# A change to a kernel

A Trainium2 kernel in raw Bass. Each change is traced through the code before it is run; then its result is given, and at the end why.

## The inputs

From the reference program:

~~~python
D_MODEL = 1024
BATCH = 1
SEQ = 1024
DEPTH = 2
CHUNK = 64
Q_BLOCK = 128
RMS_EPS = 1e-6
ROPE_BASE = 10000.0
RET_HEADS = 8
RET_QK_DIM = D_MODEL // RET_HEADS
RET_V_DIM = 2 * RET_QK_DIM
RET_QK_WIDTH = RET_HEADS * RET_QK_DIM
RET_WIDTH = RET_HEADS * RET_V_DIM
RET_IN = 2 * RET_QK_WIDTH + 2 * RET_WIDTH
MLA_HEADS = 8
MLA_NOPE = 128
MLA_ROPE = 64
MLA_V = 128
MLA_WIDTH = MLA_HEADS * MLA_V
Q_LORA = 384
KV_LORA = 256
MLA_IN = Q_LORA + MLA_WIDTH
DEPTH_2 = 1
N_MIXERS = 2
D_FF = 4 * D_MODEL
EPS = 1e-6
GLA_HEADS = 4
GLA_DK = D_MODEL // 2
GLA_DV = D_MODEL
GLA_HEAD_K = GLA_DK // GLA_HEADS
GLA_HEAD_V = GLA_DV // GLA_HEADS
GLA_GATE_RANK = 16
GLA_GATE_NORM = 16.0
GLA_CHUNK = 64
GLA_IN = 2 * GLA_DK + 2 * GLA_DV + GLA_GATE_RANK
FOX_HEADS = 16
FOX_HEAD_DIM = D_MODEL // FOX_HEADS
FOX_BLOCK = 128
FOX_IN = 3 * D_MODEL + FOX_HEADS + D_MODEL
_drawn_inputs = setup_inputs
def setup_inputs(seed=0):
    out = dict(first_inputs(seed))
    for name, value in second_inputs(seed + 1).items():
        if name != "x":
            out[name + "_2"] = value
    return out
def setup_inputs(seed=0):
    import zlib
    import numpy as np
    out = dict(_drawn_inputs(seed))
    spreads = {}
    factors = {'g_kv': 3.085,
     'g_kv_lat': 2.745,
     'g_pre_b': 2.803,
     'g_q_lat': 4.146,
     'g_post_b': 4.077,
     'l0_b_gk_2': 3.667,
     'l0_g_onorm_2': 9.0,
     'l0_norm_ffn_2': 3.868}
    for name, (base, spread) in spreads.items():
        noise = np.random.default_rng([zlib.crc32(name.encode()), seed]).standard_normal(out[name].shape)
        drawn = base * np.exp(spread * noise) if base else spread * noise
        out[name] = __import__('jax').numpy.asarray(drawn.astype(out[name].dtype))
    for name, factor in factors.items():
        out[name] = (out[name] * factor).astype(out[name].dtype)
    return out
~~~

## The kernel

This version passes the check below. Parts that the changes do not touch are left out, as marked.

~~~python
import math
import collections
import functools
import itertools
from contextlib import ExitStack
import concourse.bass as bass
import numpy as np
from concourse import mybir
F32 = mybir.dt.float32
F32R = mybir.dt.float32r
BF16 = mybir.dt.bfloat16
U32 = mybir.dt.uint32
# ... lines 13 to 16 left out
P = 128
SEQ = 1024
DM = 1024
NT = SEQ // P
KT = DM // P
HALF = 512
# ... lines 23 to 25 left out
RV = 2 * RQK
RET_CHUNK = 64
RET_W = RET_HEADS * RV
MLA_HEADS = 8
NOPE, MROPE, MV = 128, 64, 128
Q_LORA, KV_LORA = 384, 256
GLA_HEADS = 4
# ... lines 33 to 39 stand in the diff
    out = {}
    out["identity"] = np.eye(P, dtype=f)
    def rotary(width):
        half = width // 2
        inv = (f(10000.0) ** (-np.arange(half, dtype=f) / f(half))).astype(f)
        ang = np.arange(SEQ, dtype=f)[:, None] * inv[None, :]
        lay = lambda a: np.ascontiguousarray(a.astype(f).reshape(NT, P, half).transpose(1, 0, 2))
        return lay(np.cos(ang)), lay(np.sin(ang))
    out["cos_ret"], out["sin_ret"] = rotary(RQK)
    out["cos_mla"], out["sin_mla"] = rotary(MROPE)
    log_g = np.log(1.0 - np.exp2(-5.0 - np.arange(RET_HEADS, dtype=np.float64)))
    pos = np.arange(P)
    m, c = pos[:, None], pos[None, :]
    sees = (m // RET_CHUNK) <= (c // RET_CHUNK)
    dec = np.where(sees[None], np.exp(log_g[:, None, None] * (np.abs(m - c) - (c + 1))[None]), 0.0) * RQK ** -0.5
    out["ret_decay"] = np.ascontiguousarray(dec.transpose(1, 0, 2).astype(f))
    out["ret_xi"] = np.exp(log_g[None, :] * (pos[:, None] + 1)).astype(f)
    out["ret_zeta"] = (np.exp(log_g[None, :] * (P - 1 - pos[:, None])) * RQK ** -0.5).astype(f)
# ... lines 58 to 86 left out
    return np.ascontiguousarray(np.concatenate([uk, uq], axis=0).transpose(2, 1, 0, 3))
# ... lines 88 to 98 left out
    return np.ascontiguousarray(np.concatenate([row_tiles(w_uv).reshape(P, 4, HALF), rotary_columns(w_uq)], axis=1))
def retention_and_latents(nc, place, x, x_cols, gain_in, w_wide, w_narrow, gated, w, gain, g_post, x_next, g_kv, g_pre, w_lat, w_gate, g_lat,
# ... lines 101 to 105 left out
    KB = 1024
    with ExitStack() as ctx:
        def bank(name):
            return ctx.enter_context(nc.psum_tensor(name, [P, HALF], F32))
        sems = []
        def sem(name):
            sems.append(ctx.enter_context(nc.semaphore(name)))
# ... lines 113 to 143 left out
        oS = place("ra_oS", [P, 2, RV], F32, 195 * KB + 512)
# ... lines 145 to 154 left out
        def cols(t):
            src = staging if t < 2 else late_cols
# ... lines 157 to 167 left out
        KW = RET_W // P
# ... lines 169 to 177 left out
        gl = place("wa_gl", [P, 2, KW, P], F32R, 112 * KB)
# ... lines 179 to 202 left out
        with ExitStack() as first:
            def early_bank(name):
                return first.enter_context(nc.psum_tensor("ra_" + name, [P, HALF], F32))
            qkv_ps = [early_bank("qkv_ps0"), early_bank("qkv_ps1")]
            gate_ps, g_first, qkT_ps, s_ps, o_ps, k_ps = (
# ... lines 208 to 212 left out
        T_ps = [bank("la_T_ps0"), bank("la_T_ps1")]
# ... lines 214 to 255 left out
        block = ctx.enter_context(nc.Block())
# ... lines 257 to 271 left out
        def row_upper(act, kt):
            src, arrived, count = row_place(kt)
            act.wait_ge(arrived, count)
            act.activation(wh[kt][:, :], src, ACT.Copy, scale=gain[:, kt % n_gain:kt % n_gain + 1]).then_inc(wh_done, 1)
# ... lines 276 to 296 left out
        def _(sp):
# ... lines 298 to 319 left out
            def store(s, h, odd, t):
                sp.wait_ge(G_done, s + 1)
# ... lines 322 to 365 left out
            def load_row(kt):
                dst, arrived, _ = row_place(kt)
# ... lines 368 to 394 left out
            for t in range(NT):
# ... lines 396 to 399 left out
                if t in (4, 5):
                    dst = (gin, gin1)[t - 4]
# ... lines 402 to 421 left out
        def _(sp):
# ... lines 423 to 434 left out
            def load_row(kt):
                sp.wait_ge(wl_done, {9: 6, 10: 7, 11: 8, 12: 9, 13: 10, 14: 11, 15: 12}[kt])
                dst, arrived, _ = row_place(kt)
# ... lines 438 to 503 left out
        def _(act):
# ... lines 505 to 511 left out
            def first_upper(kt, half):
                act.wait_ge(first_in[half][kt // 2], 16)
                act.activation(wide[0][:, kt, half * HALF:(half + 1) * HALF], first_raw(kt, half), ACT.Copy,
                               scale=gain_in[:, kt:kt + 1]).then_inc(inh_done, 1)
# ... lines 516 to 623 left out
        def _(act):
# ... lines 625 to 631 left out
            def square_y(t, slot, stored):
# ... lines 633 to 635 left out
                act.activation(y[:, slot, :], y_ps[slot][:, :, :].rearrange("p a n -> p (a n)"), ACT.Square,
                               accum_out=sy[:, slot:slot + 1]).then_inc(sy_done, 1)
            def square_x(t):
# ... lines 639 to 645 left out
                act.activation(x_ps[:, :, :].rearrange("p a n -> p (a n)"), staging[:, t % 2, :], ACT.Square,
                               accum_out=ss[:, t:t + 1]).then_inc(ss_done, 1)
# ... lines 648 to 1278 left out
def attention(place, sems, banks, kv, cq, spare, gains, w_head, silu_gate, con, ident, staging, gated):
    kvh, kvl = kv
    cqh, cql = cq
    SCALE = (NOPE + MROPE) ** -0.5
    FAR = -1e30
    H = MLA_HEADS
    KB = 1024
# ... lines 1286 to 1319 left out
    s_ps, T_ps, j_ps, v_ps = banks
# ... lines 1321 to 1330 left out
    def groups(i):
# ... lines 1332 to 1389 left out
    def scalar(act, meanwhile):
# ... lines 1391 to 1405 left out
        def project_upper(h, u, g, first=False):
            act.wait_ge(j_mm, 4 * h + g + 1)
            dst, scale = ((qh, SCALE), (kh, 1.0))[g // 2]
            act.activation(dst[:, u, g % 2 * HALF:(g % 2 + 1) * HALF], project_bank(g, first)[:, :], ACT.Copy,
                           scale=scale).then_inc(jh_done, 1)
        def transposed_upper(h, i):
            for g, k0, nk in groups(i):
# ... lines 1413 to 1415 left out
                act.activation(pth[:, k0:k0 + nk, i % 2 * P:(i % 2 + 1) * P],
                               T_ps[g % 2][:, 0:nk * P].rearrange("p (k n) -> p k n", n=P), ACT.Copy).then_inc(Th_done, 1)
        def exponential(h, i, older):
# ... lines 1419 to 1422 left out
            act.activation(prob[:, i % 2, 0:w], s_ps[i % 2][:, :, :].rearrange("p a n -> p (a n)")[:, 0:w], ACT.Exp,
                           bias=nmax[:, i % 2:i % 2 + 1], accum_out=rsum[:, i % 2:i % 2 + 1]).then_inc(exp_done, 1)
# ... lines 1425 to 1448 left out
        def r_copy(t):
# ... lines 1450 to 1452 left out
            act.activation(qr[:, t % 2, :], (j_ps, v_ps)[t % 2][:, :], ACT.Copy, scale=SCALE).then_inc(qr_done, 1)
# ... lines 1454 to 1483 left out
        at = slice(*((2, 5), (0, 2))[part])
# ... lines 1485 to 1495 left out
        at = slice(half * HALF, (half + 1) * HALF)
        eng.wait_ge(rh_done, 2 * h + half + 1)
        eng.tensor_tensor(rl[:, at], twice[:, at], rh[:, at].bitcast(F32), ALU.subtract).then_inc(rl_done, 1)
    def gpsimd(pool):
# ... lines 1500 to 1503 left out
        pool.memset(late[0:1, :], FAR).then_inc(mask_done, 1)
# ... lines 1505 to 1541 left out
    def vector(dve, meanwhile):
        def project_lower(h, u, g, first=False):
            dve.wait_ge(jh_done, 4 * h + g + 1)
            at, bank = slice(g % 2 * HALF, (g % 2 + 1) * HALF), project_bank(g, first)
# ... lines 1546 to 1548 left out
            else:
                dve.tensor_tensor(kl[:, u, at], bank[:, :], kh[:, u, at].bitcast(F32), ALU.subtract).then_inc(jl_done, 1)
# ... lines 1551 to 1606 left out
    def tensor(pe, meanwhile):
# ... lines 1608 to 1612 left out
        def project(h, g, first=False):
# ... lines 1614 to 1621 left out
            for k in ks:
                src = k - 2 if g < 2 else k
# ... lines 1624 to 1692 left out
        for t in range(NT):
# ... lines 1694 to 1706 left out
            for k in range(4):
                last = pe.transpose(T_ps[t % 2][:, k * P:(k + 1) * P], rot[:, t % 2, k * P:(k + 1) * P], ident[:])
# ... lines 1709 to 1712 left out
        pe.wait_ge(mask_done, 1)
# ... lines 1714 to 1717 left out
        transposes(H - 1, NT - 1, 2)
        meanwhile(pe, 1)
        values(H - 1, 3, 1)
# ... lines 1721 to 1731 stand in the diff
    k, v = GLA_HEADS * GK, GLA_HEADS * GV
    qk = [w[:, :, i * k:(i + 1) * k].reshape(KT, P, GLA_HEADS, GK) for i in range(2)]
    vr = [w[:, :, 2 * k + i * v:2 * k + (i + 1) * v].reshape(KT, P, GLA_HEADS, GV) for i in range(2)]
# ... lines 1735 to 1747 stand in the diff
    qkh = place("gl_qkh", [P, KT, 2 * GK], F32R, 136 * KB)
    qkl = place("gl_qkl", [P, KT, 2 * GK], F32R, 180 * KB)
    vrh = place("gl_vrh", [P, KT, 2 * GV], F32R, 80 * KB)
    vrl = place("gl_vrl", [P, KT, 2 * GV], F32R, 96 * KB)
# ... lines 1752 to 1755 left out
    bias = place("gl_bias", [P, GLA_HEADS], F32, 79 * KB + 768)
    up_raw = place("gl_up_raw", [LOW, GK], F32, 79 * KB + 256)
    up_high = place("gl_up_high", [LOW, GK], F32R, 197 * KB)
    up = place("gl_up", [LOW, GK], F32R, 197 * KB + 512)
    parts = place("gl_parts", [LOW, 2], F32, 198 * KB)
    low_high = place("gl_low_high", [LOW, SEQ], F32R, 112 * KB)
# ... lines 1762 to 1768 stand in the diff
    k = place("gl_k", [P, SEQ], F32, 188 * KB)
# ... lines 1770 to 1782 stand in the diff
    j_ps, vr_ps, l_ps, T_ps, o_ps, k_ps = banks
    def sem(name):
        return sems("gl_" + name)
# ... lines 1786 to 1788 left out
    (ones_set, low_w_high, low_w_done, low_mm, low_high_done, low_done, up_high_done, up_done, wh_done, wl_done, z_mm, mn_done, d_done, e_done, ln_done, la_done, b_done, sub_done, exp_done,
     mul_done, qk_mm, qk_copied, vr_mm, silu_done, score_mm, part_done, mask_done, attend_mm, R_done,
     o_copied, sq_done, mo_done, ro_done, G_done) = (sem(n) for n in (
        "ones_set low_w_high low_w_done low_mm low_high_done low_done up_high_done up_done wh_done wl_done z_mm mn_done d_done e_done ln_done la_done b_done sub_done exp_done "
        "mul_done qk_mm qk_copied vr_mm silu_done score_mm part_done mask_done attend_mm R_done "
        "o_copied sq_done mo_done ro_done G_done").split())
    H = GLA_HEADS
    LAST = H * NT
    PIECES = 6
    def before(h, t, n):
        return (h, t - n) if t >= n else (h - 1, t - n + NT)
    def gates_of(h, half):
# ... lines 1801 to 1806 stand in the diff
        if i < 2:
            return qkh, qkl, range(4 * i, 4 * i + 4), 2 * GK
        return vrh, vrl, range(2 * (i - 2), 2 * (i - 2) + 2), 2 * GV
# ... lines 1810 to 1814 left out
    def sync(sp, meanwhile):
        def load_piece(h, i):
            sp.wait_ge(wl_done, PIECES * h + i - 1)
            _, _, rows, _ = piece_rows(i)
            src = w_qk if i < 2 else w_vr
            sp.dma_start(raw[:, i % 2, :], src[ds(h, 1), :, rows[0]:rows[-1] + 1, :].rearrange("a p k n -> p (a k n)"))\
# ... lines 1821 to 1824 left out
        def store(s, h, t):
            sp.wait_ge(G_done, s + 1)
            sp.dma_start(gated[t * P:(t + 1) * P, ds(h * GV, GV)], sr[:, t, :]).then_inc(g_out[t], 16)
# ... lines 1828 to 1847 left out
    def sync_early(sp, t):
        if t == 0:
            for dst, src in ((up_raw, w_up[:, 0:GK]), (bias, b_gk), (mask, masks), (parts, which)):
                sp.dma_start(dst[:], src).then_inc(con_in, 16)
# ... lines 1852 to 1882 left out
    def scalar(act, meanwhile):
# ... lines 1884 to 1889 left out
        def log_gates(h, half=None):
            at, count = gates_of(h, half)
            act.wait_ge(d_done, count)
            act.activation(mn[:, 1, at], mn[:, 1, at], ACT.Exp).then_inc(e_done, 1)
            act.wait_ge(e_done, count)
# ... lines 1895 to 1901 stand in the diff
                           ACT.Exp, scale=INV_NORM).then_inc(exp_done, 1)
        def qk_copy(h, g):
            act.wait_ge(qk_mm, 4 * h + g + 1)
            dst, scale = ((q, GK ** -0.5), (k, 1.0))[g % 2]
            act.activation(dst[:, g // 2 * HALF:(g // 2 + 1) * HALF], j_ps[:, g % 2, :], ACT.Copy,
                           scale=scale).then_inc(qk_copied, 1)
        def evacuate(s, h, t, older):
# ... lines 1909 to 1911 left out
            act.activation(v[:, t % 4, :], vr_ps[t % 2][:, 0:GV], ACT.Copy)
            if older:
                act.wait_ge(g_out[t], 16 * h)
            act.activation(sr[:, t, :], vr_ps[t % 2][:, GV:], ACT.Silu).then_inc(silu_done, 1)
        def output(s, t, older):
            act.wait_ge(attend_mm, s + 1)
            if older or t >= 2:
# ... lines 1919 to 1925 stand in the diff
                evacuate(s, h, t, older)
                if older or t >= 3:
                    _, tt = before(h, t, 3)
# ... lines 1929 to 1966 left out
    def gpsimd_early(pool):
# ... lines 1968 to 1970 left out
        pool.memset(ones[:], 1.0).then_inc(ones_set, 1)
    def gpsimd(pool):
        def rms_o(s, t):
            pool.wait_ge(sq_done, s + 1)
# ... lines 1975 to 2009 left out
    def vector(dve, meanwhile):
# ... lines 2011 to 2017 left out
        def split_gates(h, only=None):
# ... lines 2019 to 2028 left out
        def sum_gates(h, half=None):
# ... lines 2030 to 2033 left out
            for t in (range(NT) if half is None else range(BT * half, BT * half + BT)):
                at = slice(t * P, (t + 1) * P)
                last = dve.tensor_tensor_scan(b[:, at], ones[:, :], mn[:, 0, at], 0.0, ALU.mult, ALU.add)
            last.then_inc(b_done, 1)
        def exponents(h, c, older):
            dve.wait_ge(b_done, c + 1 if type(h) is int and h == 0 else h + 2)
# ... lines 2040 to 2068 stand in the diff
                dve.tensor_copy(R[:, :], k_ps[:, 0:GV]).then_inc(R_done, 1)
            else:
                dve.wait_ge(R_done, s)
                dve.scalar_tensor_tensor(R[:, :], R[:, :], last_decay[:, t:t + 1], k_ps[:, 0:GV],
                                         ALU.mult, ALU.add).then_inc(R_done, 1)
        def gate(s, t):
            dve.wait_ge(ro_done, s + 1)
            dve.wait_ge(silu_done, s + 1)
            dve.scalar_tensor_tensor(sr[:, t, :], oS[:, t % 2, :], ro[:, t % 2:t % 2 + 1], sr[:, t, :],
                                     ALU.mult, ALU.mult).then_inc(G_done, 1)
        def gather_weights(s, older):
            dve.wait_ge(score_mm, s + 1)
# ... lines 2081 to 2101 stand in the diff
                carry_state(s - 3, (t - 3) % NT, older)
            if older or t >= 4:
                gate(s - 4, (t - 4) % NT)
            if older or t >= 2:
# ... lines 2106 to 2157 left out
    def tensor(pe, meanwhile):
# ... lines 2159 to 2175 left out
        def gates(h, only=None):
# ... lines 2177 to 2190 left out
        def project_vr(s, h, t, older):
# ... lines 2192 to 2195 left out
            if older or t >= 2:
                pe.wait_ge(silu_done, s - 1)
            for r in range(KT):
                for i, (xx, w) in enumerate(((xl, vrh), (xh, vrl), (xh, vrh))):
                    last = pe.matmul(vr_ps[t % 2][:, :], xx[:, r, t * P:(t + 1) * P], w[:, r, :],
                                     start=(r == 0 and i == 0), stop=(r == KT - 1 and i == 2))
            last.then_inc(vr_mm, 1)
        def attend(s, t, older):
# ... lines 2204 to 2210 stand in the diff
                pe.matmul(o_ps[:, 0:GV], lv_rest[c][:, 0, at], R[:, :], start=False, stop=True)
            pe.matmul(k_ps[:, 0:GV], kt_[:, :], v[:, t % 4, :], start=True, stop=True).then_inc(attend_mm, 1)
        def scores(s, h, t, older):
            c, at = t // BT, slice(t % BT * P, (t % BT + 1) * P)
# ... lines 2215 to 2228 stand in the diff
                s = h * NT + t
                project_vr(s, h, t, older)
                if older or t >= 3:
# ... lines 2232 to 2240 left out
            if more:
                pe.wait_ge(mul_done, 2 * h + 2)
# ... lines 2243 to 2260 left out
        for s in range(LAST, LAST + 3):
            meanwhile(pe, s - LAST + NT)
            attend(s - 3, s % NT + NT - 3, 1)
# ... lines 2264 to 2270 stand in the diff
    KW = w.shape[0] // P
    xh, xl = xT
    y_ps, x_ps = banks
# ... lines 2274 to 2276 left out
    gh = [place(f"wb_gh{i}", [P, KW, P], F32R, row * KB) for i, row in enumerate((188, 64))]
    glo = [place(f"wb_gl{i}", [P, KW, P], F32R, row * KB) for i, row in enumerate((192, 68))]
    OWN = MLA_HEADS - 1
    gin = place("wb_gin", [P, OWN, P], F32, 72 * KB)
    first_gin = [place(f"wb_gin{t}", [P, OWN, P], F32, at_ * KB) for t, at_ in enumerate((16, 20))]
# ... lines 2282 to 2285 left out
    ss, ms, rms, sx, mx, rx = (place("wb_" + n, [P, 2], F32, SMALL + 32 * i)
                               for i, n in enumerate("ss ms rms sx mx rx".split()))
# ... lines 2288 to 2358 left out
        last = act.activation(gh[t % 2][:, 4 * half:n, :], g_place(t)[:, 4 * half:n, :], ACT.Copy)
# ... lines 2360 to 2363 left out
    def square_y(act, t):
        act.wait_ge(y_mm, t + 1)
        act.activation(xl[:, :, t * P:(t + 1) * P], y_ps[t % 2][:, :, :].rearrange("p a (k n) -> p (a k) n", n=P), ACT.Square,
                       accum_out=ss[:, t % 2:t % 2 + 1]).then_inc(ss_done, 1)
    def square_x(act, t):
        act.wait_ge(y_done, t + 1)
        act.activation(xl[:, :, t * P:(t + 1) * P], y[:, t % 2, :].rearrange("p (k n) -> p k n", k=KT), ACT.Square,
                       accum_out=sx[:, t % 2:t % 2 + 1]).then_inc(sx_done, 1)
# ... lines 2372 to 2418 left out
        last = dve.tensor_tensor(glo[t % 2][:, 4 * half:n, :], g_place(t)[:, 4 * half:n, :],
                                 gh[t % 2][:, 4 * half:n, :].bitcast(F32), ALU.subtract)
# ... lines 2421 to 2511 left out
def gla_closing(place, sems, banks, xT, w, gain, x, ident, neghalf, staging, arrived, x_next, gated, gl, wb):
    KB = 1024
    KW = w.shape[0] // P
    OWN = GV // P
    xh, xl = xT
    sr = gl.sr
    g_ps, y_ps, x_ps = banks
    WH_AT, WL_AT = [136, 180, 64, 132, 80, 84, 88, 92], [140, 184, 68, 188, 96, 100, 104, 108]
    wh = [place(f"wc_wh{kt}", [P, DM], F32R, WH_AT[kt] * KB) for kt in range(KW)]
    wl = [place(f"wc_wl{kt}", [P, DM], F32R, WL_AT[kt] * KB) for kt in range(KW)]
    gin = [place(f"wc_gin{i}", [P, KW - OWN, P], F32, at * KB) for i, at in enumerate((144, 128))]
    gh = [place(f"wc_gh{i}", [P, KW, P], F32R, at * KB) for i, at in enumerate((148, 156))]
    glo = [place(f"wc_gl{i}", [P, KW, P], F32R, at * KB) for i, at in enumerate((152, 160))]
    xin = place("wc_xin", [P, 2, DM], F32, 112 * KB)
    y = place("wc_y", [P, 2, DM], F32, 120 * KB)
    xn = place("wc_xn", [P, DM], F32, 168 * KB)
    SMALL = 198 * KB + 512 + 192
    sx, mx, rx = (place("wc_" + n, [P, 2], F32, SMALL + 32 * i) for i, n in enumerate(("sx", "mx", "rx")))
    def sem(name):
# ... lines 2531 to 2536 left out
    def load_row(sp, kt):
        if kt >= 2:
            sp.wait_ge(wl_done, kt - 1)
        else:
            sp.wait_ge(gl.wl_done, gl.pieces)
        sp.dma_start(staging[:, kt % 2, :], w[kt * P:(kt + 1) * P, :]).then_inc(raw_in[kt % 2], 16)
    def load_g(sp, t):
        if t == 0:
            sp.wait_ge(gl.z_mm, GLA_HEADS + 1)
        elif t == 1:
            sp.wait_ge(gl.exp_done, 2 * GLA_HEADS)
        else:
            sp.wait_ge(gT_mm, 2 * (t - 1))
        sp.wait_ge(gl.g_out[t], 16 * (GLA_HEADS - 1))
        sp.dma_start(gin[t % 2][:, :, :], gated[t * P:(t + 1) * P, :].rearrange("p (k n) -> p k n", n=P))\
          .then_inc(g_in[t % 2], 16)
    def load_res(sp, t):
        if t < 2:
            sp.wait_ge(gl.attend_mm, GLA_HEADS * NT)
# ... lines 2556 to 2586 left out
    def w_upper(act, kt):
        act.wait_ge(raw_in[kt % 2], 16 * (kt // 2 + 1))
        if kt == 0:
            act.wait_ge(gl.qk_mm, 4 * GLA_HEADS)
        if kt == 2:
# ... lines 2592 to 2597 stand in the diff
                       scale=gain[:, kt % OWN:kt % OWN + 1]).then_inc(wh_done, 1)
    def g_upper(act, t, half):
        act.wait_ge(gT_mm, 2 * t + half + 1)
        if half == 0:
            if t < 2:
                act.wait_ge(gl.attend_mm, (GLA_HEADS - 1) * NT + NT // 2)
# ... lines 2604 to 2607 left out
    def square_x(act, t):
        act.wait_ge(y_done, t + 1)
        act.activation(xl[:, :, t * P:(t + 1) * P], y[:, t % 2, :].rearrange("p (k n) -> p k n", k=KT), ACT.Square,
                       accum_out=sx[:, t % 2:t % 2 + 1]).then_inc(sx_done, 1)
# ... lines 2612 to 2704 left out
    def transpose_g(pe, t, half):
        if half == 0:
            pe.wait_ge(g_in[t % 2], 16 * (t // 2 + 1))
        else:
            pe.wait_ge(gl.G_done, (GLA_HEADS - 1) * NT + t + 1)
        if t == 0:
            pe.wait_ge(gl.qk_copied, 4 * GLA_HEADS)
        else:
            pe.wait_ge(gl_done, 2 * (t - 1) + half + 1)
        for k in range(4 * half, 4 * half + 4):
            mine = k - (KW - OWN)
            src = sr[:, t, mine * P:(mine + 1) * P] if mine >= 0 else gin[t % 2][:, k, :]
            last = pe.transpose(g_ps[half][:, k % 4 * P:(k % 4 + 1) * P], src, ident[:])
        last.then_inc(gT_mm, 1)
    def transpose_x(pe, t, half):
# ... lines 2720 to 2723 left out
        else:
            pe.wait_ge(gl.R_done, GLA_HEADS * NT)
# ... lines 2726 to 2728 left out
    def multiply(pe, t, kt):
        if kt == 0:
            if t == 0:
                pe.wait_ge(gl.silu_done, GLA_HEADS * NT)
            elif t == 1:
                pe.wait_ge(gl.mask_done, GLA_HEADS * NT)
# ... lines 2735 to 2767 left out
def feed_forward(place, sems, banks, x, xT, gain, w1, w2, g_final, neghalf, staging, arrived, out, gl, wc):
    KB = 1024
    NC = D_FF // HALF
    FT = HALF // P
    xh, xl = xT
    f_ps, y_ps = banks
    w1h = [place(f"ff_w1h{n}", [P, 2, HALF], F32R, at * KB) for n, at in enumerate((72, 76, 128, 148))]
    w1l = [place(f"ff_w1l{n}", [P, 2, HALF], F32R, at * KB) for n, at in enumerate((164, 192, 144, 152))]
    hh = place("ff_hh", [P, FT, SEQ], F32R, 80 * KB)
    hl = place("ff_hl", [P, FT, SEQ], F32R, 96 * KB)
    w2h = [place(f"ff_w2h{f}", [P, DM], F32R, at * KB) for f, at in enumerate((136, 180, 64, 132))]
    w2l = [place(f"ff_w2l{f}", [P, DM], F32R, at * KB) for f, at in enumerate((140, 184, 68, 188))]
    acc = [place(f"ff_acc{t}", [P, DM], F32, at * KB) for t, at in enumerate((156, 160, 112, 116, 120, 124, 172, 176))]
    relu = place("ff_relu", [P, HALF], F32, 196 * KB)
    SMALL = 198 * KB
    ss, ms, rms = (place("ff_" + n, [P, NT + 1], F32, SMALL + 64 * i) for i, n in enumerate(("ss", "ms", "rms")))
    raw = staging
    def sem(name):
        return sems("ff_" + name)
    raw_in = arrived
    (x_in, final_in, out_done, ss_done, ms_done, rms_done, wh_done,
     wl_done, f_mm, relu_done, sq_done, hh_done, hl_done, y_mm, y_added, fin_done) = (
        sem(n) for n in ("x_in final_in out_done ss_done ms_done rms_done "
                         "wh_done wl_done f_mm relu_done sq_done hh_done hl_done y_mm y_added fin_done").split())
    END = NC - 1
    def load_w(sp, c, n):
        if n < 4:
            src = w1[ds(c, 1), :, 2 * n:2 * n + 2, :].rearrange("a p k n -> p (a k n)")
        else:
            src = w2[ds(c * HALF + (n - 4) * P, P), :]
        sp.dma_start(raw[:, n % 2, :], src).then_inc(raw_in[n % 2], 16)
# ... lines 2799 to 2807 left out
    def sync(sp):
# ... lines 2809 to 2814 left out
        for t in range(NT):
            sp.dma_start(acc[t][:, :], x[t * P:(t + 1) * P, :]).then_inc(x_in, 16)
# ... lines 2817 to 2822 left out
        for t in range(NT - 1):
            sp.wait_ge(fin_done, t + 1)
            sp.dma_start(out[t * P:(t + 1) * P, :], acc[t][:, :]).then_inc(out_done, 16)
        for half in range(2):
            at = slice(half * HALF, (half + 1) * HALF)
            sp.wait_ge(fin_done, NT + half)
            sp.dma_start(out[(NT - 1) * P:NT * P, at], acc[NT - 1][:, at]).then_inc(out_done, 16)
        sp.wait_ge(out_done, 16 * (NT + 1))
    def w_upper(act, c, n):
        act.wait_ge(raw_in[n % 2], 64 * c + 16 * (n // 2) + 16)
        if n < 4:
            for k in range(2):
                kt = 2 * n + k
                last = act.activation(w1h[n][:, k, :], raw[:, n % 2, k * HALF:(k + 1) * HALF], ACT.Copy,
                                      scale=gain[:, kt:kt + 1])
# ... lines 2838 to 2840 left out
    def scalar_later(act, t):
        if t == 1:
            act.wait_ge(gl.G_done, GLA_HEADS * NT)
# ... lines 2844 to 2850 left out
    def scalar(act):
        def groups(c, first):
            for j in range(8):
# ... lines 2854 to 2860 left out
                act.wait_ge(sq_done, 8 * c + j + 1)
# ... lines 2862 to 2870 left out
        for t in range(NT - 1):
            act.wait_ge(y_added, NT * END + t + 1)
            act.activation(xl[:, :, t * P:(t + 1) * P], acc[t][:, :].rearrange("p (k n) -> p k n", k=KT), ACT.Square,
                           accum_out=ss[:, t:t + 1]).then_inc(ss_done, 1)
        for half in range(2):
            act.wait_ge(y_added, NT * END + NT + half)
            act.activation(xl[:, 4 * half:4 * half + 4, (NT - 1) * P:NT * P],
                           acc[NT - 1][:, half * HALF:(half + 1) * HALF].rearrange("p (k n) -> p k n", k=4), ACT.Square,
                           accum_out=ss[:, NT - 1 + half:NT + half]).then_inc(ss_done, 1)
# ... lines 2880 to 2908 left out
    def vector(dve):
        def groups(c, first):
            for j in range(8):
                dve.wait_ge(relu_done, 8 * c + j + 1)
                dve.scalar_tensor_tensor(f_ps[j % 2][:, :], f_ps[j % 2][:, :], 0.0, relu[:, :], ALU.max,
                                         ALU.mult).then_inc(sq_done, 1)
# ... lines 2915 to 2944 left out
        halves = [slice(half * HALF, (half + 1) * HALF) for half in range(2)]
        for half, at in enumerate(halves):
# ... lines 2947 to 2952 left out
        for at in halves:
# ... lines 2954 to 3013 left out
def build(nc, t, out):
# ... lines 3015 to 3024 left out
    with ExitStack() as whole:
        ident = whole.enter_context(nc.sbuf_tensor("ident", [P, P], F32))
        neghalf = whole.enter_context(nc.sbuf_tensor("neghalf", [P, 1], F32))
        gains = whole.enter_context(nc.sbuf_tensor("gains", [P, t["gains"].shape[1]], F32))
        staging = whole.enter_context(nc.sbuf_tensor("staging", [P, 2, DM], F32))
        arrived = {stage: [whole.enter_context(nc.semaphore(f"{stage}_arrived{i}")) for i in range(2)]
# ... lines 3031 to 3034 left out
        def place(name, shape, dt, offset):
            return nc.alloc_sbuf_tensor_at(name, shape, dt, offset=floor + offset)
        KB = 1024
# ... lines 3038 to 3040 left out
        with ExitStack() as opening:
            first = [opening.enter_context(nc.semaphore(n)) for n in (
# ... lines 3043 to 3053 left out
        with ExitStack() as first:
            def bank(name, shape=(P, HALF)):
                return first.enter_context(nc.psum_tensor(name, list(shape), F32))
            heads_banks = (bank("gl_j_ps", (P, 2, HALF)), [bank("gl_vr_ps0"), bank("gl_vr_ps1")], bank("gl_l_ps"),
                           bank("gl_T_ps"), bank("gl_o_ps"), bank("gl_k_ps"))
        with ExitStack() as zeroth:
            def bank(name, shape=(P, HALF)):
                return zeroth.enter_context(nc.psum_tensor(name, list(shape), F32))
            y_ps = bank("wb_y_ps0", (P, 2, HALF)), (bank("wb_spare", (P, 2, HALF)), bank("wb_y_ps1", (P, 2, HALF)))[1]
            opening_banks = (y_ps, [bank("wb_x_ps0"), bank("wb_x_ps1")])
        with ExitStack() as fourth:
            def bank(name, shape=(P, HALF)):
                return fourth.enter_context(nc.psum_tensor(name, list(shape), F32))
            attention_banks = ([bank(f"at_s_ps{i}", (P, 2, HALF)) for i in range(2)], [bank("at_T_ps0"), bank("at_T_ps1")],
                               bank("at_j_ps"), bank("at_v_ps"))
        with ExitStack() as second:
            def bank(name, shape=(P, HALF)):
                return second.enter_context(nc.psum_tensor(name, list(shape), F32))
# ... lines 3072 to 3074 left out
        def sems(name):
            return whole.enter_context(nc.semaphore(name))
        attended, attend = attention(place, sems, attention_banks, kv, cq, spare, gain("g_latents"), t["w_heads_b"], silu_gate,
                                     con, ident, staging, gated_b)
        wb = attention_closing(place, sems, opening_banks, xT, t["w_out_b"], x1, t["g_post_b"], ident, neghalf, staging,
                               arrived["close_b"], x2, gated_b, attended)
        gl, heads, early = gla_heads(place, sems, heads_banks, xT, gain("g_mix"), t["w_qk_c"], t["w_vr_c"], t["w_low_c"],
                                     t["w_gk_up"], t["b_gk"], con["gla_masks"], con["gla_parts"], ident, neghalf, staging,
                                     arrived["gla"], gated_c, wb)
        wc = gla_closing(place, sems, (g_ps, y_ps, x_ps), xT, t["w_out_c"], gain("g_onorm"), x2, ident, neghalf, staging,
                         arrived["close_c"], x3, gated_c, gl, wb)
        later, last = feed_forward(place, sems, (g_ps, y_ps), x3, xT, gain("g_ffn"), t["w_ff1"], t["w_ff2"], t["g_final"],
                                   neghalf, staging, arrived["ffn"], out, gl, wc)
        block = whole.enter_context(nc.Block())
# ... lines 3089 to 3124 left out
def lay_out(i):
# ... lines 3126 to 3130 left out
    arrays = {
# ... lines 3132 to 3139 left out
        "w_gk_up": np.tile(i["l0_w_gk_up_2"], (6, 1)), "b_gk": columns(i["l0_b_gk_2"]),
# ... lines 3141 to 3159 left out
~~~

## The check

Each version is built for the chip and then run in the instruction-level simulator with its race detector on. The run must end, and the outputs must be finite and agree with the reference within bounds. A version can fail by a data race, a semaphore race, a deadlock, NaN or inf, wrong values, a read of memory that it has not written, or a refusal by the build. The simulator fills memory that was never written with NaN and refuses most reads of bytes that still belong to an earlier tile. The race detector takes semaphore waits and drains, with what follows from them, as order. Queue order serves between TensorE's matmuls and transposes, except in the row-tile case below; on another engine it does not order a compute instruction's write after an earlier compute instruction's read, whatever the distance. It also counts as data races, when nothing orders them, two engines on one PSUM bank and 32-partition quadrant, reads included; two matmuls from different row tiles of one tiling mode into one bank and quadrant; and two Pool instructions in which different Q7 cores both read or both write the same 16 partitions, the cores being counted from each operand's start partition. A wait on an engine's compute instruction covers its earlier compute instructions. Most reads of SBUF or PSUM bytes last written under another tensor's name are refused, padding included.

## Change 1, to the kernel above

~~~diff
--- before.py
+++ after.py
@@ -33,7 +33,8 @@
 GK = 128
 GV = 256
 GRANK = 16
-GLA_LEVELS = 7
+GLA_BLOCKS = (1, 4, 16)
+GLA_HALF = 64
 D_FF = 4 * DM
 def shape_constants():
     f = np.float32
@@ -1721,11 +1722,15 @@
     return (Attended(sg[:, (H - 1) % 2, :], j_mm, s_mm, exp_done, v_mm, g_done, g_out, qrT_mm),
             (sync, scalar, gpsimd, vector, tensor))
 def gla_masks():
-    out = np.zeros((P, GLA_LEVELS, P // 2), np.uint32)
-    for level in range(GLA_LEVELS):
-        size = 1 << level
-        for block in range(P // (2 * size)):
-            out[2 * block * size:(2 * block + 1) * size, level, block * size:(block + 1) * size] = 1
+    out = np.zeros((P, P), np.uint32)
+    token = np.arange(P)[:, None]
+    at = 0
+    for n in GLA_BLOCKS:
+        groups = P // (4 * n)
+        for r in range(3):
+            out[:, at:at + groups] = token // n == 4 * np.arange(groups)[None, :] + r
+            at += groups
+    out[:GLA_HALF, at] = 1
     return out
 def gla_columns(w_in):
     w = w_in.reshape(KT, P, -1)
@@ -1735,13 +1740,18 @@
     lay = lambda parts: np.ascontiguousarray(np.concatenate(parts, axis=3).transpose(2, 1, 0, 3))
     return lay(qk), lay(vr), np.ascontiguousarray(np.tile(w[:, :, 2 * k + 2 * v:], (1, 1, 6)).transpose(1, 0, 2))
 Heads = collections.namedtuple("Heads", "sr pieces wl_done z_mm exp_done g_out attend_mm qk_mm b_done mul_done vr_mm qk_copied "
-                                        "silu_done mask_done R_done G_done")
+                                        "silu_done mask_done R_done G_done score_mm")
 Opening = collections.namedtuple("Opening", "meanwhile programs split wl_done y_mm y_done xl_done x_out attended")
 Closing = collections.namedtuple("Closing", "meanwhile programs split wl_done gT_mm gl_done y_mm y_done xl_done xn_done x_out")
 def gla_heads(place, sems, banks, xT, gain, w_qk, w_vr, w_low, w_up, b_gk, masks, which, ident, neghalf, staging, arrived, gated, wb):
     KB = 1024
-    NL = GLA_LEVELS
-    KD = NL
+    NL = len(GLA_BLOCKS)
+    BY_REF = (0, 96, 160)
+    QUERIES = 192
+    PARTS = 3 * NL + 2
+    LEVEL_AT = (P, P + QUERIES, 0)
+    HALVES_AT, KEYS_AT = QUERIES, QUERIES + GLA_HALF
+    MASK_AT = [3 * sum(P // (4 * m) for m in GLA_BLOCKS[:i]) for i in range(NL + 1)]
     BT = NT // 2
     INV_NORM = 1.0 / 16.0
     xh, xl = xT
@@ -1762,7 +1772,10 @@
     low = place("gl_low", [LOW, SEQ], F32R, 144 * KB)
     mn = place("gl_mn", [P, 2, SEQ], F32, 64 * KB)
     b = place("gl_b", [P, SEQ], F32, 128 * KB)
-    lv_main = [place(f"gl_lv{c}", [P, NL + 1, HALF], F32, at * KB) for c, at in enumerate((148, 112))]
+    EXPONENTS = NL * BT * QUERIES + (NL - 1) * HALF + HALF
+    lv_main = [place(f"gl_lv{c}", [P, EXPONENTS], F32, at * KB) for c, at in enumerate((148, 112))]
+    own_qk = [[place(f"gl_own_{n}{i}", [P, 2, P], F32, at) for i, at in enumerate(ats)]
+              for n, ats in (("q", (194 * KB, 148 * KB + 4 * EXPONENTS)), ("k", (77 * KB, 112 * KB + 4 * EXPONENTS)))]
     lv_rest = [place(f"gl_lv_rest{c}", [P, 2, HALF], F32, at * KB) for c, at in enumerate((164, 168))]
     last_decay = place("gl_last_decay", [P, NT], F32, 79 * KB + 800)
     q = place("gl_q", [P, SEQ], F32, 132 * KB)
@@ -1770,13 +1783,12 @@
     v = place("gl_v", [P, 4, GV], F32, 72 * KB)
     sr = place("gl_sr", [P, NT, GV], F32, 172 * KB)
     oS = place("gl_oS", [P, 2, GV], F32, 192 * KB)
-    osq = place("gl_osq", [P, GV], F32, 194 * KB)
     aT = place("gl_aT", [P, P], F32, 195 * KB)
     aT_parts = [place("gl_aT_even", [P, P], F32, 78 * KB + 256), place("gl_aT_odd", [P, P], F32, 78 * KB + 768)]
     kt_ = place("gl_kt_", [P, P], F32, 195 * KB + 512)
     R = place("gl_R", [P, GV], F32, 196 * KB)
     ones = place("gl_ones", [P, P], F32, 76 * KB)
-    mask = place("gl_mask", [P, NL, P // 2], U32, 76 * KB + 512)
+    mask = place("gl_mask", [P, P], U32, 76 * KB + 512)
     so = place("gl_so", [P, 8], F32, 79 * KB + 832)
     mo = place("gl_mo", [P, 2], F32, 79 * KB + 864)
     ro = place("gl_ro", [P, 2], F32, 79 * KB + 896)
@@ -1801,6 +1813,24 @@
         if half is None:
             return slice(0, SEQ), h + 2
         return slice(half * HALF, (half + 1) * HALF), half + 1
+    def queries(c, level):
+        at = level * BT * QUERIES
+        return lv_main[c][:, at:at + BT * QUERIES].rearrange("p (t n) -> p t n", t=BT)
+    def keys(c, level):
+        at = NL * BT * QUERIES + (level - 1) * HALF
+        return lv_main[c][:, at:at + HALF]
+    def halves(c):
+        return lv_main[c][:, EXPONENTS - HALF:EXPONENTS]
+    def own_chunk(src, t):
+        if t >= NT - 4:
+            return own_qk[src is k][t // 2 - 2][:, t % 2, :]
+        return src[:, t * P:(t + 1) * P]
+    def by_reference(c, level, r):
+        n = GLA_BLOCKS[level]
+        return queries(c, level)[:, :, BY_REF[r]:BY_REF[r] + 32 * (3 - r)].rearrange("p t (g x) -> p t g x", x=(3 - r) * n)
+    def behind_reference(src, level, r):
+        n = GLA_BLOCKS[level]
+        return src.rearrange("p (t g x) -> p t g x", t=BT, x=4 * n)[:, :, :, (r + 1) * n:]
     def gate_bank(half, first):
         return vr_ps[half][:, :] if first else j_ps[:, half, :]
     def piece_rows(i):
@@ -1895,7 +1925,8 @@
             act.activation(mn[:, 1, at], mn[:, 1, at], ACT.Ln, bias=1.0).then_inc(ln_done, 1)
         def exponentials(h, c):
             act.wait_ge(sub_done, 2 * h + c + 1)
-            act.activation(lv_main[c][:, :, :], lv_main[c][:, :, :], ACT.Exp, scale=INV_NORM)
+            act.activation(lv_main[c][:, :], lv_main[c][:, :], ACT.Exp, scale=INV_NORM)
+            act.activation(lv_rest[c][:, 1, :], lv_rest[c][:, 1, :], ACT.Exp, scale=INV_NORM)
             act.activation(lv_rest[c][:, 0, :], b[:, c * HALF:(c + 1) * HALF], ACT.Exp, scale=INV_NORM)
             act.activation(last_decay[:, BT * c:BT * (c + 1)],
                            b[:, c * HALF:(c + 1) * HALF].rearrange("p (t n) -> p t n", n=P)[:, :, P - 1],
@@ -1919,7 +1950,7 @@
                 act.wait_ge(G_done, s - 1)
             act.activation(oS[:, t % 2, :], o_ps[:, 0:GV], ACT.Copy).then_inc(o_copied, 1)
             act.wait_ge(o_copied, s + 1)
-            act.activation(osq[:, :], oS[:, t % 2, :], ACT.Square, accum_out=so[:, t % 2:t % 2 + 1]).then_inc(sq_done, 1)
+            act.activation(o_ps[:, 0:GV], oS[:, t % 2, :], ACT.Square, accum_out=so[:, t % 2:t % 2 + 1]).then_inc(sq_done, 1)
         def head(h, older, more):
             for t in range(NT):
                 s = h * NT + t
@@ -2040,29 +2071,46 @@
             if older:
                 dve.wait_ge(attend_mm, (h - 1) * NT + BT * c + BT)
             at = slice(c * HALF, (c + 1) * HALF)
-            for level in range(NL):
-                n = 1 << level
-                src = b[:, at].rearrange("p (g u n) -> p g u n", u=2, n=n)
-                dst = lv_main[c][:, level, :].rearrange("p (g u n) -> p g u n", u=2, n=n)
-                mid = src[:, :, 0, n - 1:n].broadcast_to([P, HALF // (2 * n), n])
-                dve.tensor_tensor(dst[:, :, 0, :], mid, src[:, :, 0, :], ALU.subtract)
-                dve.tensor_tensor(dst[:, :, 1, :], src[:, :, 1, :], mid, ALU.subtract)
+            for level, n in enumerate(GLA_BLOCKS):
+                if level:
+                    src = b[:, at].rearrange("p (g n) -> p g n", n=n)
+                    dve.tensor_tensor(keys(c, level).rearrange("p (g n) -> p g n", n=n),
+                                      src[:, :, n - 1:n].broadcast_to([P, HALF // n, n]), src, ALU.subtract)
+                for r in range(3):
+                    src = b[:, at].rearrange("p (t g x) -> p t g x", t=BT, x=4 * n)
+                    dve.tensor_tensor(by_reference(c, level, r), behind_reference(b[:, at], level, r),
+                                      src[:, :, :, (r + 1) * n - 1:(r + 1) * n].broadcast_to([P, BT, 32 // n, (3 - r) * n]),
+                                      ALU.subtract)
+            n = GLA_HALF
+            src = b[:, at].rearrange("p (t u n) -> p t u n", u=2, n=n)
+            dst = halves(c).rearrange("p (t u n) -> p t u n", u=2, n=n)
+            mid = src[:, :, 0, n - 1:n].broadcast_to([P, BT, n])
+            dve.tensor_tensor(dst[:, :, 0, :], mid, src[:, :, 0, :], ALU.subtract)
+            dve.tensor_tensor(dst[:, :, 1, :], src[:, :, 1, :], mid, ALU.subtract)
             src = b[:, at].rearrange("p (t n) -> p t n", n=P)
-            dve.tensor_tensor(lv_main[c][:, KD, :].rearrange("p (t n) -> p t n", n=P),
+            dve.tensor_tensor(lv_rest[c][:, 1, :].rearrange("p (t n) -> p t n", n=P),
                               src[:, :, P - 1:P].broadcast_to([P, BT, P]), src, ALU.subtract).then_inc(sub_done, 1)
         def products(h, c):
             dve.wait_ge(exp_done, 2 * h + c + 1)
             dve.wait_ge(qk_copied, 4 * h + 2 * c + 2)
             at = slice(c * HALF, (c + 1) * HALF)
             for level in range(NL):
-                n = 1 << level
-                dst = lv_main[c][:, level, :].rearrange("p (g u n) -> p g u n", u=2, n=n)
-                for u, src in enumerate((k, q)):
-                    dve.tensor_tensor(dst[:, :, u, :], dst[:, :, u, :],
-                                      src[:, at].rearrange("p (g u n) -> p g u n", u=2, n=n)[:, :, u, :], ALU.mult)
-            dve.tensor_tensor(lv_main[c][:, KD, :], lv_main[c][:, KD, :], k[:, at], ALU.mult)
-            dve.tensor_tensor(lv_rest[c][:, 0, :], lv_rest[c][:, 0, :], q[:, at], ALU.mult)
-            dve.tensor_tensor(lv_rest[c][:, 1, :], q[:, at], k[:, at], ALU.mult).then_inc(mul_done, 1)
+                if level:
+                    dve.tensor_tensor(keys(c, level), keys(c, level), k[:, at], ALU.mult)
+                for r in range(3):
+                    dst = by_reference(c, level, r)
+                    dve.tensor_tensor(dst, dst, behind_reference(q[:, at], level, r), ALU.mult)
+            dst = halves(c).rearrange("p (t u n) -> p t u n", u=2, n=GLA_HALF)
+            for u, src in enumerate((k, q)):
+                dve.tensor_tensor(dst[:, :, u, :], dst[:, :, u, :],
+                                  src[:, at].rearrange("p (t u n) -> p t u n", u=2, n=GLA_HALF)[:, :, u, :], ALU.mult)
+            if c:
+                for src in (q, k):
+                    for i in range(2):
+                        dve.tensor_copy(own_qk[src is k][i][:, :, :],
+                                        src[:, HALF + 2 * i * P:HALF + 2 * (i + 1) * P].rearrange("p (t n) -> p t n", n=P))
+            dve.tensor_tensor(lv_rest[c][:, 1, :], lv_rest[c][:, 1, :], k[:, at], ALU.mult)
+            dve.tensor_tensor(lv_rest[c][:, 0, :], lv_rest[c][:, 0, :], q[:, at], ALU.mult).then_inc(mul_done, 1)
         def carry_state(s, t, older):
             dve.wait_ge(attend_mm, s + 1)
             if t == 0:
@@ -2081,21 +2129,23 @@
             if older:
                 dve.wait_ge(attend_mm, s)
                 wait_alone(dve)
-            dve.tensor_copy(kt_[:, :], T_ps[:, P:2 * P])
-            for i, level in enumerate((0, None, 2, 1, 4, 3, 6, 5)):
-                dst, n = aT_parts[i % 2], 1 << (level or 0)
-                if i >= 2:
-                    dve.wait_ge(part_done, (NL + 1) * s + i - 1)
+            dve.tensor_copy(kt_[:, :], T_ps[:, KEYS_AT:KEYS_AT + P])
+            dve.copy_predicated(aT_parts[0][:, :], ident[:].bitcast(U32), l_ps[:, 0:P]).then_inc(part_done, 1)
+            dve.copy_predicated(aT_parts[1][:, GLA_HALF:], mask[:, MASK_AT[-1]:MASK_AT[-1] + 1].broadcast_to([P, GLA_HALF]),
+                                T_ps[:, HALVES_AT:HALVES_AT + GLA_HALF]).then_inc(part_done, 1)
+            i = 2
+            for level, n in enumerate(GLA_BLOCKS):
+                bank, groups = (l_ps, l_ps, T_ps)[level], P // (4 * n)
+                for r in range(3):
+                    dve.wait_ge(part_done, PARTS * s + i - 1)
                     wait_alone(dve)
-                if level is None:
-                    last = dve.copy_predicated(dst[:, :], ident[:].bitcast(U32), T_ps[:, 0:P])
-                else:
-                    last = dve.copy_predicated(
-                        dst[:, :].rearrange("p (g u n) -> p g u n", u=2, n=n)[:, :, 1, :],
-                        mask[:, level, :].rearrange("p (g n) -> p g n", n=n),
-                        l_ps[:, level * (P // 2):(level + 1) * (P // 2)].rearrange("p (g n) -> p g n", n=n))
-                last.then_inc(part_done, 1)
-            dve.wait_ge(part_done, (NL + 1) * s + NL + 1)
+                    at, x, w = LEVEL_AT[level] + BY_REF[r], (3 - r) * n, MASK_AT[level] + r * groups
+                    dve.copy_predicated(
+                        aT_parts[i % 2][:, :].rearrange("p (g x) -> p g x", x=4 * n)[:, :, (r + 1) * n:],
+                        mask[:, w:w + groups].unsqueeze(2).broadcast_to([P, groups, x]),
+                        bank[:, at:at + groups * x].rearrange("p (g x) -> p g x", x=x)).then_inc(part_done, 1)
+                    i += 1
+            dve.wait_ge(part_done, PARTS * s + PARTS)
             dve.tensor_tensor(aT[:, :], aT_parts[0][:, :], aT_parts[1][:, :], ALU.add).then_inc(mask_done, 1)
         def step(s, h, t, older):
             if older or t >= 3:
@@ -2204,7 +2254,7 @@
             c, at = t // BT, slice(t % BT * P, (t % BT + 1) * P)
             pe.wait_ge(mask_done, s + 1)
             if older:
-                pe.wait_ge(o_copied, s)
+                pe.wait_ge(sq_done, s)
                 pe.wait_ge(R_done, s)
             pe.matmul(o_ps[:, 0:GV], aT[:, :], v[:, t % 4, :], start=True, stop=(t == 0))
             if t:
@@ -2215,14 +2265,14 @@
             pe.wait_ge(mul_done, 2 * h + c + 1)
             if older:
                 pe.wait_ge(mask_done, s)
-            pe.matmul(T_ps[:, 0:P], ones[:, :], lv_rest[c][:, 1, at], start=True, stop=True)
-            pe.transpose(T_ps[:, P:2 * P], lv_main[c][:, KD, at], ident[:])
+            qc, kc = own_chunk(q, t), own_chunk(k, t)
+            pe.transpose(T_ps[:, KEYS_AT:KEYS_AT + P], lv_rest[c][:, 1, at], ident[:])
+            pe.matmul(l_ps[:, 0:P], kc, qc, start=True, stop=True)
             for level in range(NL):
-                n = 1 << level
-                last = pe.matmul(l_ps[:, level * (P // 2):(level + 1) * (P // 2)].rearrange("p (g n) -> p g n", n=n),
-                                 lv_main[c][:, level, at],
-                                 lv_main[c][:, level, at].rearrange("p (g u n) -> p g u n", u=2, n=n)[:, :, 1, :],
-                                 start=True, stop=True)
+                pe.matmul((l_ps, l_ps, T_ps)[level][:, LEVEL_AT[level]:LEVEL_AT[level] + QUERIES],
+                          keys(c, level)[:, at] if level else kc, queries(c, level)[:, t % BT, :], start=True, stop=True)
+            last = pe.matmul(T_ps[:, HALVES_AT:HALVES_AT + GLA_HALF], halves(c)[:, at],
+                             halves(c)[:, t % BT * P + GLA_HALF:(t % BT + 1) * P], start=True, stop=True)
             last.then_inc(score_mm, 1)
         def head(h, older, more):
             for t in range(NT):
@@ -2264,7 +2314,7 @@
             if s < LAST + 2:
                 scores(s - 2, H - 1, s % NT + NT - 2, 1)
     return (Heads(sr, PIECES * H, wl_done, z_mm, exp_done, g_out, attend_mm, qk_mm, b_done, mul_done, vr_mm, qk_copied,
-                  silu_done, mask_done, R_done, G_done),
+                  silu_done, mask_done, R_done, G_done, score_mm),
             (sync, scalar, gpsimd, vector, tensor), (sync_early, scalar_early, gpsimd_early, vector_early))
 def attention_closing(place, sems, banks, xT, w, x, g_post, ident, neghalf, staging, arrived, x_next, gated, at):
     KB = 1024
@@ -2592,6 +2642,7 @@
             act.wait_ge(gl.b_done, GLA_HEADS + 1)
         if kt == 3:
             act.wait_ge(gl.mul_done, 2 * GLA_HEADS)
+            act.wait_ge(gl.score_mm, GLA_HEADS * NT - 4)
         if kt == 4:
             act.wait_ge(gl.vr_mm, GLA_HEADS * NT)
         act.activation(wh[kt][:, :], staging[:, kt % 2, :], ACT.Copy,
~~~

### Trace

1. Hunks in order.
 - Constants: `GLA_LEVELS` becomes `GLA_BLOCKS = (1, 4, 16)` and `GLA_HALF`.
 - `gla_masks` becomes [128, 128].
 - `Heads` gains `score_mm`.
 - Layout constants `BY_REF`, `PARTS`, `LEVEL_AT`, `MASK_AT` are added.
 - `lv_main` is flattened and four `own_qk` tiles are added.
 - `osq` is dropped and `mask` shrinks.
 - Helpers `queries`, `keys`, `halves`, `own_chunk`, `by_reference`, `behind_reference` are added.
 - `exponentials` takes row 1 of `lv_rest`.
 - The square goes into `o_ps`.
 - `exponents`, `products`, `gather_weights` and `scores` are rewritten.
 - `attend` waits `sq_done`.
 - `w_upper` waits `score_mm`.

2. Bytes. `EXPONENTS` = 3·4·192 + 2·512 + 512 = 3840 floats, 15 KB. `lv_main` takes 148–163 and 112–127 KB. The own tiles are 1 KB each: q at 194–195 and 163–164, k at 77–78 and 127–128. `mask` is 512 bytes, 76.5–77, so k0 stops before `gl_aT_even` at 78.25. q0 takes the bytes of `osq` and stops before `aT` at 195. The own tiles and `mask` overlap nothing within the heads.

3. Is every exponent written before the Exp reads it? `BY_REF` gives widths 96, 64, 32, which fill 192. Keys exist for levels 1 and 2, and `halves` fills the last 512. Total 2304+1024+512 = 3840, all of the tile. At n=16, r=0: 96/48 = 2 groups, and the source has 128/64 = 2 groups with x from 16 to 63, which is 48. At n=1, r=2: 32 groups of 1. The shapes agree. The operands have three free dims after the partition, matching the three 3-D patterns that the Trainium skill gives `tensor_tensor` in its DVE scalar-operand page.

4. Algebra. A key is scaled by (end of its block − b_k), a query by (b_q − end of block r); both are at most 0 for falling sums. For a key in block r the two ends are the same token. At level 0 the key factor is 1, so raw `kc` is right. Pairs inside 4, 16, 64 and across the halves of 128 are covered once, and the diagonal comes from `kc`ᵀ`qc`. Mask columns: 96, 24 and 6 give `MASK_AT` = 0, 96, 120, 126, and column 126 is the half mask. Every pair keeps one i and therefore one parity of `aT_parts`. The values come out as before.

5. PSUM. `l_ps` holds 0:128, 128:320, 320:512. `T_ps` holds 0:192, 192:256, 256:384. Each matmul fits a bank, and nothing accumulates across them, so start flags clearing the bank's bits do no harm. `last.then_inc(score_mm, 1)` covers the earlier ones. `pe.wait_ge(mask_done, s)` holds the next overwrite behind all DVE reads. `copy_predicated` takes one PSUM input and SBUF masks.

6. `part_done`: 2 + 9 increments per step, `PARTS` = 11. At s=0, i=2 waits 1, meaning part 0 has ended; i=10 waits 9; the add waits 11. At s=31 the add waits 352. For the first two predicated copies of step s, `dve.wait_ge(attend_mm, s)` follows `mask_done` s, so the old add has finished reading. No write meets an open read.

7. `o_ps` as scratch. ACT writes it after `act.wait_ge(o_copied, s + 1)`. PE writes it again after `pe.wait_ge(sq_done, s)`. After the last head, the bank goes to the closing; `Heads` exports neither `o_copied` nor `sq_done`, so a guard would have to come through another count. `G_done` follows `ro_done`, which follows `sq_done`. The half-0 wait of `transpose_x` is left out.

8. Own tiles in the heads. `products(h, 1)` writes them after `qk_copied` 4h+4. Earlier on DVE, `exponents(h, 1)` waited attend 8(h−1)+8, so the previous head's scores are past. `scores` for t≥4 waits `mul_done` 2h+2, which covers the copies. `t//2 - 2` gives 0,0,1,1. First use of 194 KB: the bytes were `wb_gl0`, read by PE in the previous closing. The upper-half q projection needs the last x tile, produced after those matmuls, so `qk_copied` 4 orders it.

9. Direct reads of `q` and `k` for t<4. The next head's projections follow the t loop and `pe.wait_ge(mul_done, 2 * h + 2)`. By t=7 PE has passed the scores up to t=5, and ACT waits `qk_mm`. TensorE completes matmuls in order, as the Trainium skill's tensor page says. This is why chunks 0–3 need no copies.

10. `lv_rest` row 1 is now written in `exponents`, earlier than in `products`. For later heads the attend wait covers the last transposes and matmuls. For head 0, ACT already wrote row 0 of the same tile with no printed wait but `sub_done`. Whether 166–168 and 170–172 KB still serve the previous closing then depends on `wb` places that are left out.

11. Closing over `q` and `k`: `wc_wh3` at 132 KB is `q`, `wc_wl3` at 188 KB is `k`. The last direct read is `scores(27)`, `score_mm` 28 = 32−4, exactly the new wait. `wl3` needs `wh3` first. Could ACT block itself? `scores(27)` runs at PE step 29 behind `project_vr(29)`, which needs `evacuate(27)`, and `attend(26)`, which needs the square of 25, at ACT step 28. ACT must reach `w_upper(3)` after that step. Its slot is left out; an earlier slot would hang.

12. Closing over the own tiles. `wc_y` slot 1 (124–128 KB) covers k1; `y` for t=1 follows `multiply(1)`, which waits `mask_done` 32. The feed-forward tiles at 76 and 192 KB come later still. `wc_gl1` at 160–164 KB covers q1, read by `scores(30)` and `scores(31)`. The printed wait of `g_upper` for t<2 is attend 28, which guarded the old `lv_main[0]` and does not cover these. Only half 1 of t=1 reaches 163 KB. It needs `transpose_g(1, 1)`, behind `G_done` 26 and `gl_done` 2. If the lower halves are on DVE behind `gather_weights(31)`, or that transpose is queued after `scores(31)`, the order holds. Those queue positions are left out.

13. Weighing. Shapes, bytes, masks, counts and the loop reuse close on printed lines. Among the points that stay open are q1 under `wc_gl1` (a possible race) and the slot of `w_upper(3)` (a possible hang). Neither is shown to fail, and the new wait matches the exact last read. The riskiest new access is the direct read of `q` under `wc_wh3`, closed by `act.wait_ge(gl.score_mm, GLA_HEADS * NT - 4)`. The forecast is a pass, with a race over 163 KB as the main alternative.

Verdict before the run: it passes the check (chance of passing: 66 in 100).

### Result

The version failed with a data race.

~~~text
RaceCondition: Single-core race (core 0)
READ(gl_own_q1_9803) without proper synchronization with prior op WRITE(wc_gl1_9845) which is DVE instruction #2193, but this READ is only synchronized with DVE instructions through #2190.
Prior Instruction I-14784 : DVE TensorTensor wait:S[wc_gh_done]>=4 out=[dt.float32r@wc_gl1_9845_set+512:[[1024, 128], [1, 512]]] in=[dt.float32@wc_g_ps1_set:[[512, 128], [1, 512]], dt.float32@wc_gh1_9843_set+512:[[1024, 128], [1, 512]]] op=AluOpType.subtract  update:S[wc_gl_done]++1
Current Instruction I-18895 :  PE Matmult out=[dt.float32@gl_l_ps_set:[[512, 128], [1, 128]]] in=[dt.float32@gl_own_q1_9803_set:[[256, 128], [1, 128]], dt.float32@gl_own_k1_9805_set:[[256, 128], [1, 128]]] start_tensor_calc=True stop_tensor_calc=True tile_size=(128, 128) tile_position=(0, 0) 
~~~

## Trying a fix

Step 12 found this: the DVE write `wc_gl1_9845_set+512` (162–164 KB) precedes the PE read of `gl_own_q1_9803` at 163 KB. The tile must outlive `scores(31)`; exchanging it with `gl_lv_rest0`, whose last reader attend 28 covers, avoids a wait that might deadlock.

~~~diff
--- before.py
+++ after.py
@@ -1776,6 +1776,6 @@
     lv_main = [place(f"gl_lv{c}", [P, EXPONENTS], F32, at * KB) for c, at in enumerate((148, 112))]
     own_qk = [[place(f"gl_own_{n}{i}", [P, 2, P], F32, at) for i, at in enumerate(ats)]
-              for n, ats in (("q", (194 * KB, 148 * KB + 4 * EXPONENTS)), ("k", (77 * KB, 112 * KB + 4 * EXPONENTS)))]
-    lv_rest = [place(f"gl_lv_rest{c}", [P, 2, HALF], F32, at * KB) for c, at in enumerate((164, 168))]
+              for n, ats in (("q", (194 * KB, 167 * KB)), ("k", (77 * KB, 112 * KB + 4 * EXPONENTS)))]
+    lv_rest = [place(f"gl_lv_rest{c}", [P, 2, HALF], F32, at * KB) for c, at in enumerate((163, 168))]
     last_decay = place("gl_last_decay", [P, NT], F32, 79 * KB + 800)
     q = place("gl_q", [P, SEQ], F32, 132 * KB)
~~~

`gl_lv_rest0` takes 163–167 KB and the own q tile 167–168 KB, which no printed closing tile uses. `ff_w1l0` covers it later, likely behind the reads of `v` under `ff_w1h0`. The space total is unchanged. The main risk is head 0: `exponents` now writes 165–166 KB earlier than the exponentials did, over an attention-closing tile whose place is left out. A second hidden race is also possible, but a pass is more likely. Chance of passing: 80 in 100.

The patched version passed the check.

The run confirms the exchange: no race remains, and head 0's first writes to the moved `gl_lv_rest0` pass. It cures the fault by placement, adding no wait and giving up nothing of the change. "which no printed closing tile uses" holds for 164–168 KB but not for 163–164 KB: `wc_gl1` covers that, now under attend 28. That `ff_w1l0` comes late enough was a guess at left-out lines. No chip ran the patched version.

## Why change 1 failed

The deciding rule is the check's: semaphore waits order accesses. Before the change the closing's printed guard, attend 28, was enough, because `lv_main[0]`, then 16 KB at 148–164 KB, served only chunks 0–3.

A chip could be harmed: the Trainium skill's overview calls engines parallel unless a semaphore stands between them, and the write can replace q before the matmul reads it (not run).

The trace in hindsight. Step 12 named the exact pair and the uncovered guard: "does not cover these". It then left the order to unseen queue positions, and step 13 weighed that as a pass. Step 13 also named the wrong access as the riskiest: `q` under `wc_wh3` has a wait on its exact last read, while q1 under `wc_gl1` has no printed wait on its own.

The printed code left room for an early slot. `scores` 30 stands at PE step 32, while `attend` 27 stands at PE step 30, so attend 28 can be met two steps before that read. `meanwhile(pe, s - LAST + NT)` stands ahead of `scores` 30 in step 32, a printed slot for other PE work. `transpose_g(1, 1)` asks of the heads only `G_done` 26, reached by `gate(25)` at DVE step 29. Neither hint fixes the slot, but with no printed wait on `scores` 30 a late slot should not have been counted on.

The possible hang of step 11 did not occur: the patched version keeps the `score_mm` wait, and its run ended.

To carry over. When a change parks longer-lived data in the freed tail of a tile, recompute the last reader of those bytes and compare it with what every later tenant of the address waits for, itself or through another wait.
